# Transformer block with three attention variants, convolutional gated feed-forward and embedding gate

A Trainium2 kernel in Tile, and a series of changes to it. Each change is traced through the code, then its result is given.

The kernel normalises 512 tokens, projects them to queries, keys and values for eight head pairs of three attention kinds, applies the output projection, and then runs a convolutional gated feed-forward and a gated embedding term. Large matmuls split each fp32 operand into a high and a low F32R part and add three products in a PSUM bank. The main loop walks projection units called slots; `run` interleaves each unit's matmuls with generators that the table `T` assigns to slots, such as `qk_cols`, `scores` and `values`. Until `pe.pinned = False` TensorE keeps written order, while the other engines may be reordered except under `tc.manual_schedule` or `tc.keep_in_program_order`. Tracked reads and writes of tiles order the engines, and tags with a fixed number of slots bound how far any of them runs ahead.

## The kernel

This version passes the check below.

~~~python
from contextlib import ExitStack
import concourse.bass as bass
import concourse.tile as tile
from concourse import mybir
from concourse.masks import make_identity
from concourse._compat import with_exitstack
F32 = mybir.dt.float32
F32R = mybir.dt.float32r
BF16 = mybir.dt.bfloat16
AF = mybir.ActivationFunctionType
ALU = mybir.AluOpType
AX = mybir.AxisListType
P = 128
D = 1024
S = 512
NT = S // P
KD = D // P
HD = 64
FF = 2816
NF = FF // P
PLE = 256
EPS = 1e-6
NEG = -1e30
CLIP = 128
NREL = 2 * CLIP + 1
LAM0 = 0.2
SLOPES = [2.0 ** (-8.0 * (h + 1) / 4) for h in range(4)]
IN_COLS = 3590
@with_exitstack
def kernel_body(ctx: ExitStack, tc: tile.TileContext, x, p, ln_mix, w_in, qk_gain,
                             lam_params, subln_gain, fgate_bias, rel_bias, w_out, ln_ffn, w_up,
                             conv_w, conv_b, w_down, ln_ple, w_ple_gate, w_ple_proj, out):
    nc = tc.nc
    x = x[0]
    p = p[0, 0]
    out = out[0]
    w_in, w_out, w_up, w_down = w_in[0], w_out[0], w_up[0], w_down[0]
    w_ple_gate, w_ple_proj = w_ple_gate[0], w_ple_proj[0]
    def f32(ap):
        return ap.bitcast(F32)
    cp = ctx.enter_context(tc.tile_pool(name="cp", bufs=1))
    dp = ctx.enter_context(tc.tile_pool(name="dp", bufs=1, space=bass.MemoryType.DRAM))
    ps = ctx.enter_context(tc.tile_pool(name="ps", bufs=1, space=bass.MemoryType.PSUM))
    class PE:
        pinned = False
        def matmul(self, *a, **k):
            ins = nc.tensor.matmul(*a, **k)
            if self.pinned:
                tc.keep_in_program_order(ins)
        def transpose(self, *a, **k):
            ins = nc.tensor.transpose(*a, **k)
            if self.pinned:
                tc.keep_in_program_order(ins)
    pe = PE()
    def bank(tag, name):
        return ps.tile([P, 512], F32, tag=tag, bufs={"z": 2, "s": 2, "t": 3, "o": 1}[tag], name=name)
    h = cp.tile([P, NT, D], F32, tag="h", name="h")
    Th = [cp.tile([P, 4, S], F32R, tag=f"Th{g}", name=f"Th{g}") for g in range(2)]
    Tl = [cp.tile([P, 4, S], F32R, tag=f"Tl{g}", name=f"Tl{g}") for g in range(2)]
    ident = cp.tile([P, P], F32, tag="ident", name="ident")
    make_identity(nc, ident)
    nhalf = cp.tile([P, 8], F32, tag="nhalf", name="nhalf")
    nc.vector.memset(nhalf, -0.5)
    onec = cp.tile([P, 1], F32, tag="onec", name="onec")
    nc.vector.memset(onec, 1.0)
    rstd = cp.tile([P, NT, 4], F32, tag="rstd", name="rstd")
    WARM = 6
    cols0 = cp.tile([P, 104], F32, tag="cols0", name="cols0")
    cols1 = cp.tile([P, 96], F32, tag="cols1", name="cols1")
    def load_gain(pool, tag, rtag, bufs, vec, name):
        g = pool.tile([P, D], F32, tag=tag, bufs=bufs, name=name)
        row = pool.tile([1, D], F32, tag=rtag, bufs=bufs, name=name + "_row")
        nc.sync.dma_start(out=row, in_=vec.unsqueeze(0))
        nc.gpsimd.partition_broadcast(g, row)
        return g
    pi = ctx.enter_context(tc.tile_pool(name="pi", bufs=1))
    W = {"pool": pi, "n": 768, "raw": 4, "hi": 8, "lo": 8}
    def load_w(src_fn, nk, m, n, name, eng=nc.vector, gain=None, later=False):
        wp, we = W["pool"], W["n"]
        raw = wp.tile([P, we], F32, tag="wraw", bufs=W["raw"], name=f"{name}_r")
        for dst, src in src_fn(raw):
            nc.sync.dma_start(out=dst, in_=src)
        hi = wp.tile([P, we], F32R, tag="whi", bufs=W["hi"], name=f"{name}_h")
        lo = wp.tile([P, we], F32R, tag="wlo", bufs=W["lo"], name=f"{name}_l")
        hv, lv = (t[:, : nk * n].rearrange("p (k c) -> p k c", k=nk) for t in (hi, lo))
        rv = raw[:, : nk * m].rearrange("p (k c) -> p k c", k=nk)
        if later:
            def split():
                nc.scalar.copy(hv[:, :, :m], rv)
                eng.tensor_tensor(out=lv[:, :, :m], in0=rv, in1=f32(hv[:, :, :m]), op=ALU.subtract)
                return hv, lv
            return split
        if gain is not None and eng is nc.gpsimd:
            for k in range(nk):
                eng.tensor_scalar(rv[:, k], rv[:, k], gain[:, k : k + 1], 1.0, ALU.mult, ALU.mult)
        if gain is None or eng is nc.gpsimd:
            nc.scalar.copy(hv[:, :, :m], rv)
            eng.tensor_tensor(out=lv[:, :, :m], in0=rv, in1=f32(hv[:, :, :m]), op=ALU.subtract)
        else:
            for k in range(nk):
                hk, lk, rk = (v[:, k, :m] for v in (hv, lv, rv))
                nc.scalar.activation(hk, rk, AF.Copy, scale=gain[:, k : k + 1])
                nc.vector.scalar_tensor_tensor(lk, rk, gain[:, k : k + 1], f32(hk), ALU.mult, ALU.subtract)
        return hv, lv
    def load_rect(w, k0, nk, c0, ncol, name, eng=nc.vector, gain=None):
        rows = w[k0 * P : (k0 + nk) * P, c0 : c0 + ncol].rearrange("(k p) c -> p k c", p=P)
        return load_w(lambda raw: [(raw[:, : nk * ncol].rearrange("p (k c) -> p k c", k=nk), rows)],
                      nk, ncol, ncol, name, eng, gain)
    def mm3(acc, ah, al, bh, bl, first, last):
        pe.matmul(acc, ah, bh, start=first, stop=False)
        pe.matmul(acc, ah, bl, start=False, stop=False)
        pe.matmul(acc, al, bh, start=False, stop=last)
    def token_stats(t, src, junk):
        r = rstd[:, t, :]
        nc.scalar.activation(junk, src, AF.Square, accum_out=r[:, 0:1])
        nc.gpsimd.tensor_scalar(r[:, 1:2], r[:, 0:1], 1.0 / D, EPS, ALU.mult, ALU.add)
        nc.gpsimd.tensor_tensor(out=r[:, 2:3], in0=r[:, 1:2], in1=nhalf[:, 0:1], op=ALU.pow)
        nc.gpsimd.tensor_scalar(r[:, 3:4], r[:, 2:3], r[:, 2:3], 1.0 / HD, ALU.mult, ALU.mult)
    def split_cols(src, t, g, name, gain=None):
        pt = bank("t", f"{name}_t{t}_{g}")
        for k in range(4):
            pe.transpose(pt[:, k * P : (k + 1) * P], src[:, k * P : (k + 1) * P], ident)
        v = pt.rearrange("p (k c) -> p k c", k=4)
        dh = Th[g][:, :, t * P : (t + 1) * P]
        dl = Tl[g][:, :, t * P : (t + 1) * P]
        if gain is None:
            nc.scalar.copy(dh, v)
            nc.vector.tensor_tensor(out=dl, in0=v, in1=f32(dh), op=ALU.subtract)
            return
        gk = [gain[:, 4 * g + k : 4 * g + k + 1] for k in range(4)]
        for k in range(4):
            nc.scalar.activation(dh[:, k], v[:, k], AF.Copy, scale=gk[k])
        for k in range(4):
            nc.vector.scalar_tensor_tensor(dl[:, k], v[:, k], gk[k], f32(dh[:, k]), ALU.mult, ALU.subtract)
    def tcol(T, k, t):
        return T[k // 4][:, k % 4, t * P : (t + 1) * P]
    p1 = tc.tile_pool(name="p1", bufs=1, side="right")
    ap = p1.__enter__()
    oall = ap.tile([P, 6, S], F32, tag="oall", name="oall")
    def in_w(c0, stride, ngrp, extra, name, pool_kk=()):
        n = ngrp * P + extra
        m = ngrp * P
        res = []
        for kk in range(KD // 2):
            def fn(raw, kk=kk):
                v = raw[:, : 2 * m].rearrange("p (k g c) -> p k g c", k=2, g=ngrp)
                return [(v[:, k], bass.AP(w_in.tensor, w_in.offset + (2 * kk + k) * P * IN_COLS + c0,
                                          [[IN_COLS, P], [stride, ngrp], [1, P]])) for k in range(2)]
            def load(later=False, kk=kk, fn=fn):
                if later:
                    return load_w(fn, 2, m, n, f"{name}_{kk}", nc.vector, None, True)
                hi, lo = load_w(fn, 2, m, n, f"{name}_{kk}", nc.gpsimd if kk in pool_kk else nc.vector)
                if extra:
                    src = wfg[:, 2 * kk : 2 * kk + 2, :]
                    nc.scalar.copy(hi[:, :, m:n], src)
                    nc.vector.tensor_tensor(out=lo[:, :, m:n], in0=src, in1=f32(hi[:, :, m:n]), op=ALU.subtract)
                return hi, lo
            res.append(load)
        return res, n
    def load_x(t, c=slice(0, D)):
        nc.sync.dma_start(out=h[:, t, c], in_=x[t * P : (t + 1) * P, c])
    gmix = cp.tile([P, KD], F32, tag="gmix", name="gmix")
    gmix_r = oall[0:KD, 2, NREL : NREL + P]
    nc.scalar.dma_start(out=gmix_r, in_=ln_mix[0].rearrange("(k p) -> k p", p=P))
    nc.scalar.preload_act_table_set("natural_log_exp_and_others")
    first_w, _ = in_w(0, 512, 3, 0, "A0")
    load_x(0, slice(0, S))
    first_w = [first_w[0](True), load_x(0, slice(S, D)), *(w(True) for w in first_w[1:])]
    del first_w[1]
    for t in range(1, NT):
        load_x(t)
    pe.pinned = True
    wm = bank("t", "warm")
    for _ in range(WARM):
        pe.transpose(wm[:, 0:P], ident, ident)
    pe.transpose(wm[:, P : P + KD], gmix_r, ident[0:KD, 0:KD])
    nc.scalar.copy(gmix, wm[:, P : P + KD])
    def first_norm(t):
        for g in range(2):
            split_cols(h[:, t, g * S : (g + 1) * S], t, g, "n1", gmix)
            yield
        token_stats(t, h[:, t, :], ap.tile([P, D], BF16, tag="e3", bufs=2, name=f"n1_sq{t}"))
    with tc.manual_schedule(engines={mybir.EngineType.Activation, mybir.EngineType.DVE}):
        n0 = first_norm(0)
        next(n0)
        ws0 = [first_w[0]()]
        for _ in range(WARM):
            pe.transpose(wm[:, 0:P], ident, ident)
        next(n0)
        ws0 += [w() for w in first_w[1:]]
        for _ in n0:
            pass
    first_w = ws0
    rows0 = ap.tile([P, P], F32, tag="e0", bufs=2, name="rows0")
    rows1 = ap.tile([P, P], F32, tag="e0", bufs=2, name="rows1")
    nc.vector.memset(rows0, 0.0)
    nc.vector.memset(rows1, 0.0)
    tc.keep_in_program_order(nc.gpsimd.dma_start(out=rows0[0:6, :].rearrange("r (j c) -> r j c", j=2),
                        in_=bass.AP(qk_gain.tensor, qk_gain.offset, [[HD, 6], [0, 2], [1, HD]])))
    tc.keep_in_program_order(nc.gpsimd.dma_start(out=rows0[6:7, :].rearrange("r (j c) -> r j c", j=2),
                        in_=bass.AP(subln_gain.tensor, subln_gain.offset, [[HD, 1], [0, 2], [1, HD]])))
    tc.keep_in_program_order(nc.gpsimd.dma_start(out=rows0[8:96, :], in_=conv_w[0, 0:2].rearrange("w (f p) -> (w f) p", p=P)))
    tc.keep_in_program_order(nc.gpsimd.dma_start(out=rows0[96:104, :], in_=ln_ple[0].rearrange("(k p) -> k p", p=P)))
    tc.keep_in_program_order(nc.gpsimd.dma_start(out=rows1[8:52, :], in_=conv_w[0, 2].rearrange("(f p) -> f p", p=P)))
    tc.keep_in_program_order(nc.gpsimd.dma_start(out=rows1[52:96, :], in_=conv_b[0].rearrange("(f p) -> f p", p=P)))
    fgb = ap.tile([P, 6], F32, tag="fgb", name="fgb")
    tc.keep_in_program_order(nc.gpsimd.dma_start(out=fgb, in_=bass.AP(fgate_bias.tensor, fgate_bias.offset, [[0, P], [1, 6]])))
    lam_t = ap.tile([P, 4, HD], F32, tag="e1", bufs=2, name="lam_t")
    tc.keep_in_program_order(nc.gpsimd.dma_start(out=lam_t, in_=bass.AP(lam_params.tensor, lam_params.offset, [[0, P], [HD, 4], [1, HD]])))
    relt = oall[0:6, 2, 0:NREL]
    tc.keep_in_program_order(nc.gpsimd.dma_start(out=relt, in_=rel_bias[0]))
    gq = cp.tile([P, 8], F32, tag="gq", name="gq")
    def columns():
        pc = bank("t", "pc")
        pe.transpose(pc[:, 0:P], rows0, ident)
        pe.transpose(pc[:, P : 2 * P], rows1, ident)
        nc.vector.tensor_copy(cols0, pc[:, 0:104])
        nc.vector.tensor_copy(cols1, pc[:, P : P + 96])
        nc.gpsimd.tensor_scalar(gq[:, 0:6], cols0[:, 0:6], HD ** -0.5, 1.0, ALU.mult, ALU.mult)
        nc.gpsimd.tensor_scalar(gq[:, 6:7], cols0[:, 6:7], 1.0 - LAM0, 1.0, ALU.mult, ALU.mult)
        yield
    lam_p = ap.tile([P, 2, HD], F32, tag="e0", bufs=2, name="lam_p")
    nc.vector.tensor_tensor(out=lam_p[:, 0, :], in0=lam_t[:, 0, :], in1=lam_t[:, 1, :], op=ALU.mult)
    nc.vector.tensor_tensor(out=lam_p[:, 1, :], in0=lam_t[:, 2, :], in1=lam_t[:, 3, :], op=ALU.mult)
    lam_s = ap.tile([P, 4], F32, tag="lams", name="lam_s")
    nc.vector.tensor_reduce(out=lam_s[:, 0:2], in_=lam_p, axis=AX.X, op=ALU.add)
    nc.scalar.activation(lam_s[:, 2:4], lam_s[:, 0:2], AF.Exp)
    nlam = ap.tile([P, 1], F32, tag="nlam", name="nlam")
    nc.vector.tensor_tensor(out=nlam, in0=lam_s[:, 3:4], in1=lam_s[:, 2:3], op=ALU.subtract)
    nc.gpsimd.tensor_scalar(nlam, nlam, -LAM0, 1.0, ALU.add, ALU.mult)
    EU = 640
    rel_x = dp.tile([6, P, 640], F32, tag="rel_x", name="rel_x")
    def rel_tables():
        ec = ap.tile([6, EU - NREL], F32, tag="e2", bufs=2, name="ec")
        nc.vector.memset(ec, 0.0)
        nc.vector.tensor_scalar(ec, ec, relt[:, NREL - 1 : NREL], 1.0, ALU.add, ALU.mult)
        er = ap.tile([6, NREL], F32, tag="e2", bufs=2, name="er")
        rev = bass.AP(relt.tensor, relt.offset + NREL - 1, [relt.ap[0], [-1, NREL]])
        nc.vector.tensor_copy(er, rev)
        rel_d = dp.tile([6, EU], F32, tag="rel_d", name="rel_d")
        tc.keep_in_program_order(nc.scalar.dma_start(out=rel_d[:, : EU - NREL], in_=ec))
        tc.keep_in_program_order(nc.scalar.dma_start(out=rel_d[:, EU - NREL :], in_=er))
        tc.keep_in_program_order(nc.scalar.dma_start(out=rel_x, in_=bass.AP(rel_d.tensor, rel_d.offset, [[EU, 6], [0, P], [1, EU]])))
        yield
    dist = oall[:, 5, :]
    tc.keep_in_program_order(
        nc.gpsimd.iota(dist, [[-1, S]], base=384, channel_multiplier=1, allow_small_or_imprecise_dtypes=True))
    nc.vector.scalar_tensor_tensor(dist, dist, -1.0, dist, ALU.mult, ALU.max)
    bones = oall[:, 4, 0:P]
    nc.gpsimd.memset(bones, 0.0)
    nc.gpsimd.memset(bones[0:HD, 0:HD], 1.0)
    nc.gpsimd.memset(bones[HD:P, HD:P], 1.0)
    wfg = ap.tile([P, KD, 6], F32, tag="wfg", name="wfg")
    tc.keep_in_program_order(nc.gpsimd.dma_start(out=wfg, in_=w_in[:, 2432:2438].rearrange("(k p) c -> p k c", p=P)))
    fg = oall[:, 3, :].rearrange("p (t c) -> p t c", t=NT)
    nc.vector.memset(fg, 0.0)
    def qk_zn(z, zn, t, name):
        sq = ap.tile([P, 2 * P], F32, tag="sq", bufs=1, name=f"{name}_sq{t}")
        nc.scalar.activation(sq, z[:, 0 : 2 * P], AF.Square)
        rs = ap.tile([P, 8], F32, tag="rs", bufs=3, name=f"{name}_rs{t}")
        nc.vector.tensor_reduce(out=rs[:, 0:4], in_=sq.rearrange("p (g c) -> p g c", c=HD), axis=AX.X, op=ALU.add)
        nc.gpsimd.tensor_scalar(rs[:, 0:4], rs[:, 0:4], rstd[:, t, 3:4], EPS, ALU.mult, ALU.add)
        nc.gpsimd.tensor_tensor(out=rs[:, 4:8], in0=rs[:, 0:4], in1=nhalf[:, 0:4], op=ALU.pow)
        nc.vector.scalar_tensor_tensor(zn[:, t, :].rearrange("p (g c) -> p g c", c=HD),
                                       z[:, 0 : 2 * P].rearrange("p (g c) -> p g c", c=HD), rstd[:, t, 2:3],
                                       rs[:, 4:8].unsqueeze(2).broadcast_to([P, 4, HD]), ALU.mult, ALU.mult)
    def feature_cols(zn, j, name):
        pt = bank("t", f"{name}_p")
        for t in range(NT):
            pe.transpose(pt[:, t * P : (t + 1) * P], zn[:, t, j * P : (j + 1) * P], ident)
        return pt
    UP, DN = slice(0, HD), slice(HD, P)
    HALF = (UP, DN)
    KL = [[ap.tile([P, S], F32R, tag=f"kl{b}{i}", name=f"kl{b}{i}") for i in range(2)] for b in range(2)]
    KL_FREE = list(KL)
    def key_zeros():
        for b in range(2):
            for i in range(2):
                c = HALF[1 - i]
                tc.keep_in_program_order(nc.gpsimd.tensor_scalar(
                    KL[b][i][c, :], onec[c, :].broadcast_to([HD, S]), 0.0, 1.0, ALU.mult, ALU.mult))
        yield
    def move(dst, src):
        nc.gpsimd.tensor_scalar(dst, f32(src), 1.0, 1.0, ALU.mult, ALU.mult)
    def split_q(zn, g, name):
        pt = feature_cols(zn, 0, name)
        q0, q1 = (ap.tile([P, S], F32R, tag="q", bufs=4, name=f"{name}_q{i}") for i in range(2))
        lo = ap.tile([P, S], F32R, tag="ql", bufs=1, name=f"{name}_ql")
        nc.scalar.activation(q0, pt, AF.Identity, scale=g)
        nc.vector.scalar_tensor_tensor(lo, pt, g, f32(q0), ALU.mult, ALU.subtract)
        move(q1[DN], q0[DN])
        move(q0[DN], lo[UP])
        move(q1[UP], lo[DN])
        return q0, q1
    def split_k(zn, g, name):
        pt = feature_cols(zn, 1, name)
        k0, k1 = (ap.tile([P, S], F32R, tag="k", bufs=4, name=f"{name}_k{i}") for i in range(2))
        kl = KL_FREE.pop(0)
        nc.scalar.activation(k0, pt, AF.Identity, scale=g)
        for hh in range(2):
            c = HALF[hh]
            nc.vector.scalar_tensor_tensor(kl[hh][c, :], pt[c, :], g[c, :], f32(k0[c, :]), ALU.mult, ALU.subtract)
        move(k1[DN], k0[DN])
        move(k1[UP], k0[DN])
        move(k0[DN], k0[UP])
        return (k0, k1), kl
    GAIN = {"A": 0, "B": 2, "C": 4}
    V, QK, ZN = {}, {}, {}
    def project(ws, n, t, z, evac, prefetch):
        for k in range(KD):
            wh, wl = ws[k // 2]
            mm3(z[:, :n], tcol(Th, k, t), tcol(Tl, k, t), wh[:, k % 2, :], wl[:, k % 2, :], k == 0, k == KD - 1)
            if k < KD - 1:
                yield
        evac()
        for w in prefetch:
            w()
        yield
    def in_unit(pr, part, n, t, ws, prefetch):
        name = f"{pr}{'b' if part else ''}"
        if t == 0:
            ZN[pr, part] = ap.tile([P, NT, 2 * P], F32, tag="zn", bufs=2, name=f"{name}_zn")
            if part == 0:
                V[pr] = ap.tile([P, NT, 2 * P], F32R, tag="V", bufs=3, name=f"{pr}_V")
        z = bank("s" if pr == "A0" and t % 2 else "z", f"{name}_z{t}")
        def evac():
            if part == 0:
                v = V[pr]
                vh = bass.AP(v.tensor, v[:, t, :].offset, [v.ap[0], [192, 2], [1, HD]])
                zv = z[:, 2 * P : 3 * P].rearrange("p (g c) -> p g c", c=HD)
                nc.scalar.activation(vh, zv, AF.Copy, scale=rstd[:, t, 2:3])
                nc.vector.scalar_tensor_tensor(v[:, t, HD : HD + P].rearrange("p (g c) -> p g c", c=HD), zv,
                                               rstd[:, t, 2:3], f32(vh), ALU.mult, ALU.subtract)
            elif n > 2 * P:
                nc.vector.scalar_tensor_tensor(fg[:, t, 0:6], z[:, 2 * P : 2 * P + 6], rstd[:, t, 2:3], fgb,
                                               ALU.mult, ALU.add)
            qk_zn(z, ZN[pr, part], t, name)
        return project(ws, n, t, z, evac, prefetch)
    def qk_cols(pr, part):
        g = GAIN[pr[0]]
        zn = ZN[pr, part]
        q = split_q(zn, gq[:, g : g + 1], f"{pr}_q{part}")
        yield
        QK[pr, part] = (q, *split_k(zn, cols0[:, g + 1 : g + 2], f"{pr}_k{part}"))
        yield
    fk_d = dp.tile([6, S], F32, tag="fk_d", name="fk_d")
    fq = ap.tile([P, NT, 8], F32, tag="fq", name="fq")
    def forget_cumsum():
        xv = fg[:, :, 0:6]
        fa = ap.tile([P, NT, 6], F32, tag="fa", name="fa")
        nc.vector.scalar_tensor_tensor(fa, xv, -1.0, xv, ALU.mult, ALU.max)
        nc.scalar.activation(fa, fa, AF.Exp, scale=-1.0)
        nc.scalar.activation(fa, fa, AF.Ln, bias=onec)
        nc.vector.scalar_tensor_tensor(xv, xv, 0.0, fa, ALU.min, ALU.subtract)
        yield
        pf = bank("t", "pf")
        for t in range(NT):
            pe.transpose(pf[:, t * P : (t + 1) * P], fg[:, t, :], ident)
        fs = ap.tile([P, S], F32, tag="bias", bufs=3, name="fs")
        ones = ap.tile([P, S], F32, tag="bias", bufs=3, name="f_ones")
        nc.gpsimd.memset(ones, 1.0)
        nc.vector.tensor_tensor_scan(fs, ones, pf, 0.0, ALU.mult, ALU.add)
        nf = ap.tile([6, S], F32, tag="bias", bufs=3, name="nf")
        nc.vector.tensor_scalar(nf, fs[0:6, :], -1.0, 1.0, ALU.mult, ALU.mult)
        nc.sync.dma_start(out=fk_d, in_=nf)
        yield
        pq = bank("t", "pq")
        for t in range(NT):
            pe.transpose(pq[:, t * P : (t + 1) * P], fs[:, t * P : (t + 1) * P], ident)
        nc.vector.tensor_copy(fq[:, :, 0:6], pq.rearrange("p (t c) -> p t c", t=NT)[:, :, 0:6])
        yield
    ptc = [ap.tile([P, S], F32R, tag=f"ptc{b}", name=f"ptc{b}") for b in range(2)]
    for b in range(2):
        nc.scalar.activation(ptc[b][:, 0:P], ident, AF.Copy, scale=0.0)
    def head_bias(kind, hd):
        tb = ap.tile([P, S], F32, tag="bias", bufs=3, name=f"bias_{kind}{hd}")
        if kind == "A":
            nc.gpsimd.tensor_scalar(tb, dist, -SLOPES[hd], 1.0, ALU.mult, ALU.mult)
        elif kind == "C":
            src = bass.AP(rel_x.tensor, rel_x[hd].offset + P - 1, [[EU - 1, P], [1, S]])
            nc.sync.dma_start(out=tb, in_=src)
        else:
            nc.sync.dma_start(out=tb, in_=bass.AP(fk_d.tensor, fk_d[hd : hd + 1, :].offset, [[0, P], [1, S]]))
        if kind != "B":
            nc.gpsimd.memset(tb[0:HD, S - HD : S], NEG)
            return lambda qb: [(0, tb[:, S - (qb + 1) * P : S])]
        dg = ap.tile([P, S], F32, tag="fbias", bufs=2, name=f"dg_{hd}")
        nc.gpsimd.affine_select(dg.rearrange("p (b c) -> p b c", b=NT), tb.rearrange("p (b c) -> p b c", b=NT),
                                pattern=[[0, NT], [-1, P]], compare_op=ALU.is_ge, fill=NEG, base=0,
                                channel_multiplier=1)
        return lambda qb: ([(0, tb[:, : qb * P])] if qb else []) + [(qb * P, dg[:, qb * P : (qb + 1) * P])]
    def softmax_map(m, hh, qb, bias, rowb, name):
        L = (qb + 1) * P
        N = max(L, 256)
        q, k, kl = m[0][hh], m[1][hh], m[2]
        c = slice(qb * P, L)
        sp = bank("s", f"{name}_s")
        pe.matmul(sp[:, :N], q[:, c], k[:, :N], start=True, stop=False)
        pe.matmul(sp[:, :N], q[:, c], kl[hh][:, :N], start=False, stop=True)
        e = ap.tile([P, L], F32, tag=f"e{qb}", bufs=2, name=f"{name}_e")
        st = ap.tile([P, 4], F32, tag="st", bufs=12, name=f"{name}_st")
        init = 3.0e38
        for n, (c0, tab) in enumerate(bias):
            c = slice(c0, c0 + tab.shape[1])
            acc = st[:, 3 * n : 3 * n + 1]
            nc.vector.tensor_tensor_reduce(out=e[:, c], in0=sp[:, c], in1=tab, scale=-1.0, scalar=init,
                                           op0=ALU.add, op1=ALU.min, accum_out=acc)
            init = acc
        if rowb is not None:
            nc.vector.scalar_tensor_tensor(st[:, 0:1], init, rowb, rowb, ALU.subtract, ALU.add)
            init = st[:, 0:1]
        nc.scalar.activation(e, e, AF.Exp, scale=-1.0, bias=init, accum_out=st[:, 1:2])
        nc.vector.reciprocal(st[:, 2:3], st[:, 1:2])
        return e, st
    BIAS, PROB, PT, O, PTC_OF = {}, {}, {}, {}, []
    def scores(pr, hh, qbs):
        kind, i = pr[0], int(pr[1])
        hd = 2 * i + hh
        if (pr, hh) not in BIAS:
            BIAS[pr, hh] = head_bias(kind, hd)
            PROB[pr, hh] = []
        for qb in qbs:
            bq = BIAS[pr, hh](qb)
            rowb = fq[:, qb, hd : hd + 1] if kind == "B" else None
            e, st = softmax_map(QK[pr, 0], hh, qb, bq, rowb, f"{pr}_{hh}_{qb}")
            if kind == "A":
                yield
                e2, st2 = softmax_map(QK[pr, 1], hh, qb, bq, rowb, f"{pr}_{hh}_{qb}b")
                nc.gpsimd.tensor_scalar(e2, e2, st2[:, 2:3], nlam, ALU.mult, ALU.mult)
                nc.vector.scalar_tensor_tensor(e, e, st[:, 2:3], e2, ALU.mult, ALU.add)
            else:
                nc.gpsimd.tensor_scalar(e, e, st[:, 2:3], 1.0, ALU.mult, ALU.mult)
            PROB[pr, hh].append(e)
            if hh == 1 and qb == NT - 1:
                KL_FREE.extend(QK[pr, part][2] for part in range(2) if (pr, part) in QK)
            yield
    def prob_cols(pr, hh):
        probs = PROB[pr, hh]
        tiles = []
        for kb in range(2):
            n = (NT - kb) * P
            pt = bank("t", f"{pr}_{hh}_pt{kb}")
            for qb in range(kb, NT):
                pe.transpose(pt[:, (qb - kb) * P : (qb - kb + 1) * P], probs[qb][:, kb * P : (kb + 1) * P], ident)
            th = ap.tile([P, S], F32R, tag="pth", bufs=3, name=f"{pr}_{hh}_pth{kb}")
            tl = ap.tile([P, S], F32R, tag="ptl", bufs=3, name=f"{pr}_{hh}_ptl{kb}")
            nc.scalar.copy(th[:, :n], pt[:, :n])
            nc.vector.tensor_tensor(out=tl[:, :n], in0=pt[:, :n], in1=f32(th[:, :n]), op=ALU.subtract)
            tiles.append((th[:, :n], tl[:, :n]))
            yield
        assert not PTC_OF
        PTC_OF.append((pr, hh))
        pt = bank("t", f"{pr}_{hh}_ptc")
        pe.transpose(pt[:, P : 2 * P], probs[3][:, 3 * P : 4 * P], ident)
        pe.transpose(pt[:, 2 * P : 3 * P], probs[2][:, 2 * P : 3 * P], ident)
        pe.transpose(pt[:, 3 * P : 4 * P], probs[3][:, 2 * P : 3 * P], ident)
        th, tl = ptc
        nc.scalar.copy(th[:, P:], pt[:, P:])
        nc.vector.tensor_tensor(out=tl[:, P:], in0=pt[:, P:], in1=f32(th[:, P:]), op=ALU.subtract)
        tiles.append((th[:, 2 * P :], tl[:, 2 * P :]))
        tiles.append((th[:, : 2 * P], tl[:, : 2 * P]))
        PT[pr, hh] = tiles
        yield
    def values(pr, hh):
        if hh == 0:
            O[pr] = oall[:, pairs.index(pr) % 6, :]
        base = hh * HD
        po = bank("o", f"{pr}_{hh}_po")
        for kb in range(NT):
            off = min(kb, 2) * P
            v = V[pr][:, kb, hh * P : (hh + 1) * P]
            for j in range(2):
                pe.matmul(po[:, off:], v, PT[pr, hh][kb][j], start=kb == 0 and j == 0, stop=kb == 3 and j == 1)
            if kb % 2 == 1 and kb < 3:
                yield
        PTC_OF.remove((pr, hh))
        other = HD - base
        tmp = ap.tile([P, S], F32, tag="otmp", bufs=1, name=f"{pr}_{hh}_ot")
        nc.scalar.copy(tmp[base : base + HD, :], po[other : other + HD, :])
        nc.vector.tensor_tensor(out=O[pr][base : base + HD, :], in0=po[base : base + HD, :],
                                in1=tmp[base : base + HD, :], op=ALU.add)
        yield
    def subln(pr):
        o = O[pr]
        sq = ap.tile([P, S], F32, tag="otmp", bufs=1, name=f"{pr}_osq")
        nc.scalar.activation(sq, o, AF.Square)
        pm = bank("o", f"{pr}_pm")
        pe.matmul(pm, bones, sq, start=True, stop=True)
        mt = ap.tile([P, S], F32, tag="fbias", bufs=2, name=f"{pr}_mt")
        nc.vector.tensor_scalar(mt, pm, 1.0 / HD, EPS, ALU.mult, ALU.add)
        y = ap.tile([P, S], F32, tag="fbias", bufs=2, name=f"{pr}_y")
        nc.scalar.activation(y, mt, AF.Ln)
        nc.scalar.activation(y, y, AF.Exp, scale=-0.5)
        nc.vector.tensor_tensor(out=sq, in0=y, in1=y, op=ALU.mult)
        nc.vector.scalar_tensor_tensor(sq, sq, -0.5, mt, ALU.mult, ALU.mult)
        nc.vector.scalar_tensor_tensor(y, sq, 1.5, y, ALU.add, ALU.mult)
        nc.vector.scalar_tensor_tensor(o, o, gq[:, 6:7], y, ALU.mult, ALU.mult)
        yield
    def split_o(k0, k1, c, eng=nc.vector):
        g, ks = k0 // 4, slice(k0 % 4, (k1 - 1) % 4 + 1)
        o = oall[:, k0 % 6 : (k1 - 1) % 6 + 1, c]
        nc.scalar.copy(Th[g][:, ks, c], o)
        eng.tensor_tensor(out=Tl[g][:, ks, c], in0=o, in1=f32(Th[g][:, ks, c]), op=ALU.subtract)
    def out_unit(n, t, ks, wts, prefetch):
        acc = bank("s" if n and ks[0] else "z", f"wo_{ks[0]}_{n}_{t}")
        for k in ks:
            mm3(acc, tcol(Th, k, t), tcol(Tl, k, t), wts[k][0][:, 0], wts[k][1][:, 0], k == ks[0], k == ks[-1])
            if k != ks[-1]:
                yield
        hv = h[:, t, n * S : (n + 1) * S]
        nc.vector.tensor_tensor(out=hv, in0=hv, in1=acc, op=ALU.add)
        for w in prefetch:
            w()
        yield
    pairs = ["A0", "A1", "B0", "B1", "B2", "C0", "C1", "C2"]
    parts = []
    for i in range(2):
        parts.append((f"A{i}", 0, i * P, 512, 3, 0))
        parts.append((f"A{i}", 1, 256 + i * P, 512, 2, 6 if i == 0 else 0))
    for i in range(3):
        parts.append((f"B{i}", 0, 1280 + i * P, 384, 3, 0))
    for i in range(3):
        parts.append((f"C{i}", 0, 2438 + i * P, 384, 3, 0))
    steps = {}
    def at(slot, gen, *args, start=1):
        steps.setdefault(slot, []).append((start, gen, args))
    def run(fill, todo):
        todo = [(start, gen(*args)) for start, gen, args in todo]
        for j in range(8):
            next(fill, None)
            while todo and j >= todo[0][0]:
                try:
                    next(todo[0][1])
                    break
                except StopIteration:
                    todo.pop(0)
        for _ in fill:
            pass
        for _, g in todo:
            for _ in g:
                pass
    T = {
        "n1": (0, 6), "n2": (0, 7), "n3": (2, 2), "col": (4, 1), "kz": (3, 5), "A0a": (6, 2), "A0b": (9, 0), "fc": (9, 2),
        "A1a": (15, 0), "A1b": (17, 3), "rel": (11, 0), "A0s01": (10, 1), "A0s02": (11, 1), "A0p0": (12, 5), "A0s11": (12, 5),
        "A0v0": (14, 6), "A0s12": (14, 1), "A0p1": (15, 4), "A0v1": (16, 3), "A0n": (17, 0), "A1s01": (18, 3), "A1s02": (18, 7),
        "A1p0": (20, 6), "A1s11": (20, 7), "A1v0": (21, 7), "A1s12": (21, 4), "A1p1": (23, 3), "A1v1": (24, 2), "A1n": (27, 2),
        "B0a": (22, 0), "B0s0": (24, 1), "B0s1": (24, 0), "B0p0": (25, 1), "B0v0": (26, 0), "B0p1": (26, 1), "B0v1": (27, 1),
        "B1a": (24, 4), "B1s0": (25, 4), "B1s1": (26, 3), "B1p0": (27, 1), "B1v0": (28, 1), "B1p1": (28, 3), "B1v1": (29, 1),
        "B2a": (28, 7), "B2s0": (29, 1), "B2s1": (30, 1), "B2p0": (31, 2), "B2v0": (32, 1), "B2p1": (32, 1), "B2v1": (33, 1),
        "C0a": (32, 5), "C0s0": (33, 5), "C0s1": (34, 4), "C0p0": (34, 4), "C0v0": (35, 7), "C0p1": (36, 1), "C0v1": (36, 6),
        "C1a": (36, 3), "C1s0": (37, 5), "C1s1": (38, 4), "C1p0": (38, 6), "C1v0": (40, 1), "C1p1": (40, 2), "C1v1": (41, 1),
        "C2a": (40, 5), "C2s0": (41, 2), "C2s1": (42, 1), "C2p0": (43, 1), "C2v0": (44, 1), "C2p1": (44, 2), "C2v1": (45, 4),
        "wA0b": (0, 0), "wA1a": (1, 0), "wA1b": (1, 0), "wB0a": (1, 0), "wB1a": (0, 0), "wB2a": (1, 0), "wC0a": (2, 0),
        "wC1a": (0, 0), "wC2a": (0, 0),
    }
    def add(key, gen, *args):
        at(T[key][0], gen, *args, start=T[key][1])
    POOL_KK = ((), (3,), (1, 3), (1, 2, 3), range(4))
    for t in range(1, NT):
        add(f"n{t}", first_norm, t)
    add("col", columns)
    add("kz", key_zeros)
    add("A0a", qk_cols, "A0", 0)
    add("A0b", qk_cols, "A0", 1)
    add("fc", forget_cumsum)
    add("A1a", qk_cols, "A1", 0)
    add("A1b", qk_cols, "A1", 1)
    add("rel", rel_tables)
    for pr in ("A0", "A1"):
        add(pr + "s01", scores, pr, 0, (0, 1))
        add(pr + "s02", scores, pr, 0, (2, 3))
        add(pr + "p0", prob_cols, pr, 0)
        add(pr + "v0", values, pr, 0)
        add(pr + "s11", scores, pr, 1, (0, 1))
        add(pr + "s12", scores, pr, 1, (2, 3))
        add(pr + "p1", prob_cols, pr, 1)
        add(pr + "v1", values, pr, 1)
        add(pr + "n", subln, pr)
    for pr in ("B0", "B1", "B2", "C0", "C1", "C2"):
        add(pr + "v1", values, pr, 1)
    for pr in ("B0", "B1", "B2", "C0", "C1", "C2"):
        add(pr + "a", qk_cols, pr, 0)
        add(pr + "s0", scores, pr, 0, range(NT))
        add(pr + "s1", scores, pr, 1, range(NT))
        add(pr + "p0", prob_cols, pr, 0)
        add(pr + "v0", values, pr, 0)
        add(pr + "p1", prob_cols, pr, 1)
    for k in steps:
        steps[k].sort(key=lambda x: x[0])
    pe.pinned = True
    wo = {}
    def WO(k, n):
        return nc.gpsimd if n == 1 or k >= 6 else nc.vector
    def wo_load(k, n):
        def load():
            wo[k, n] = load_rect(w_out, k, 1, n * S, S, f"wo{k}_{n}", WO(k, n))
        return load
    slot = 0
    ws = first_w
    for j, (pr, part, c0, stride, ngrp, extra) in enumerate(parts):
        n = ngrp * P + extra
        nxt = []
        if j + 1 < len(parts):
            q = parts[j + 1]
            loads, _ = in_w(q[2], q[3], q[4], q[5], f"{q[0]}{'b' if q[1] else ''}", POOL_KK[T["w" + q[0] + "ab"[q[1]]][0]])
            pre = [[lambda f=f: nxt.append(f())] for f in loads]
        else:
            pre = [[wo_load(k, 0) for k in ks] for ks in ((0, 1), (2, 3), (4,), (5,))]
        for t in range(NT):
            run(in_unit(pr, part, n, t, ws, pre[t]), steps.get(slot, []))
            slot += 1
            if slot >= 37:
                c = slice((slot - 37) * P, (slot - 36) * P)
                split_o(0, 4, c)
                if slot < 40:
                    split_o(4, 5, c)
        ws = nxt
    split_o(4, 5, slice(3 * P, S))
    split_o(5, 6, slice(0, S))
    for n in range(2):
        for t in range(NT):
            wts = {k: wo[k, n] for k in range(6)}
            pre = []
            if n == 0:
                pre = [wo_load(k, 1) for k in ((0, 1), (2, 3), (4,), (5,))[t]]
            else:
                pre = [wo_load(6 + t // 2, t % 2)]
            if slot == T["C1v1"][0] + 1:
                split_o(6, 7, slice(0, S))
            run(out_unit(n, t, range(6), wts, pre), steps.get(slot, []))
            slot += 1
    split_o(7, 8, slice(0, S))
    def last_out(t):
        for n in range(2):
            for _ in out_unit(n, t, (6, 7), {k: wo[k, n] for k in (6, 7)}, []):
                pass
    p1.__exit__(None, None, None)
    mp = ctx.enter_context(tc.tile_pool(name="mp", bufs=1, side="right", reuse_waits="tile"))
    def mtmp(dt, m, name):
        return mp.tile([P, S * m], dt, tag="conv", bufs=6, name=name)
    pproj = mp.tile([P, NT, D], F32, tag="pproj", name="pproj")
    g_ffn = load_gain(mp, "gain", "gainrow", 1, ln_ffn[0], "g_ffn")
    HN = {}
    def ffn_norm(t):
        token_stats(t, h[:, t, :], mtmp(BF16, 2, f"n2_sq{t}"))
        HN[t] = []
        for g in range(2):
            c = slice(g * S, (g + 1) * S)
            hn = mtmp(F32, 1, f"n2_hn{t}_{g}")
            nc.vector.scalar_tensor_tensor(hn, h[:, t, c], rstd[:, t, 2:3], g_ffn[:, c], ALU.mult, ALU.mult)
            HN[t].append(hn)
    def ffn_cols(t):
        for g in range(2):
            split_cols(HN[t][g], t, g, "n2")
    pT, WPP = [], {}
    def ple_cols():
        pin = mp.tile([P, NT, PLE], F32, tag="pin", name="pin")
        nc.sync.dma_start(out=pin, in_=p.rearrange("(t p) c -> p t c", p=P))
        for k in range(2):
            pt = bank("t", f"pT{k}")
            for t in range(NT):
                pe.transpose(pt[:, t * P : (t + 1) * P], pin[:, t, k * P : (k + 1) * P], ident)
            th = mp.tile([P, S], F32R, tag=f"pTh{k}", name=f"pTh{k}")
            tl = mp.tile([P, S], F32R, tag=f"pTl{k}", name=f"pTl{k}")
            nc.scalar.copy(th, pt)
            nc.vector.tensor_tensor(out=tl, in0=pt, in1=f32(th), op=ALU.subtract)
            pT.append((th, tl))
    def ple_load(n):
        WPP[n] = [load_rect(w_ple_proj, k, 1, n * S, S, f"wpp{k}_{n}", nc.gpsimd) for k in range(2)]
    def ple_unit(n, t):
        acc = bank("zs"[t % 2], f"pp_{n}_{t}")
        for k in range(2):
            a, b = (o[:, t * P : (t + 1) * P] for o in pT[k])
            mm3(acc, a, b, WPP[n][k][0][:, 0], WPP[n][k][1][:, 0], k == 0, k == 1)
        nc.scalar.copy(pproj[:, t, n * S : (n + 1) * S], acc)
    U, UW = {}, {}
    def load_up(f):
        eng = nc.gpsimd if f == 0 else nc.vector
        w6 = [load_rect(w_up, 0, 6, c * P, P, f"wu{c}", eng) for c in (f, NF + f)]
        def fn(raw):
            v = raw[:, : 4 * P].rearrange("p (g k c) -> p g k c", g=2, k=2)
            return [(v[:, g], w_up[6 * P : 8 * P, c * P : (c + 1) * P].rearrange("(k p) c -> p k c", p=P))
                    for g, c in enumerate((f, NF + f))]
        w2 = load_w(fn, 4, P, P, f"wu{f}_2")
        for g, c in enumerate((f, NF + f)):
            UW[c] = [tuple(w[:, k] for w in w6[g]) for k in range(6)] + [tuple(w[:, 2 * g + k] for w in w2) for k in range(2)]
    def up_part(f, c):
        if f not in UW:
            load_up(f)
        if f not in U:
            U[f] = bank("z" if f < NF else "s", f"u{f}")
        for k in range(KD):
            hi, lo = UW[f][k]
            mm3(U[f][:, c], hi, lo, Th[k // 4][:, k % 4, c], Tl[k // 4][:, k % 4, c], k == 0, k == KD - 1)
    def conv(f):
        u = U[f]
        c = mp.tile([P, S], F32, tag="conv", bufs=6, name=f"c{f}")
        nc.scalar.activation(c, u, AF.Identity, scale=cols1[:, 8 + f : 9 + f], bias=cols1[:, 52 + f : 53 + f])
        nc.vector.scalar_tensor_tensor(c[:, 1:], u[:, : S - 1], cols0[:, 52 + f : 53 + f], c[:, 1:], ALU.mult, ALU.add)
        nc.vector.scalar_tensor_tensor(c[:, 2:], u[:, : S - 2], cols0[:, 8 + f : 9 + f], c[:, 2:], ALU.mult, ALU.add)
        return c
    def ff_half(fs, a, n=2):
        c = slice(a * S // n, (a + 1) * S // n)
        for f in fs:
            up_part(f, c)
            yield
            up_part(NF + f, c)
            yield
    def ff_act(f):
        cg, cv = conv(f), conv(NF + f)
        nc.scalar.activation(cg, cg, AF.Silu)
        nc.vector.tensor_tensor(out=cg, in0=cg, in1=cv, op=ALU.mult)
        gh = mp.tile([P, S], F32R, tag="gh", bufs=12, name=f"gh{f}")
        gl = mp.tile([P, S], F32R, tag="gl", bufs=12, name=f"gl{f}")
        nc.scalar.copy(gh, cg)
        nc.vector.tensor_tensor(out=gl, in0=cg, in1=f32(gh), op=ALU.subtract)
        gT[f] = (gh, gl)
    def down(fs, n, after=None):
        tail = len(fs) - 4
        accs = [bank("t" if t < 3 else "o", f"dn_{fs[0]}_{n}_{t}") for t in range(NT)]
        wts = []
        def mm(i, t):
            a, b = (g[:, t * P : (t + 1) * P] for g in gT[fs[i]])
            mm3(accs[t], a, b, *wts[i], i == 0, i == len(fs) - 1)
        for i in range(0, len(fs), 2):
            for j in range(2):
                hi, lo = load_rect(w_down, fs[i + j], 1, n * S, S, f"wd{fs[i + j]}_{n}")
                wts.append((hi[:, 0], lo[:, 0]))
                for t in range(NT if i < tail else 0):
                    mm(i + j, t)
        for t in range(NT):
            for i in range(tail, len(fs)):
                mm(i, t)
            hv = h[:, t, n * S : (n + 1) * S]
            nc.vector.tensor_tensor(out=hv, in0=hv, in1=accs[t], op=ALU.add)
            if after is not None:
                after(t)
    gT = {}
    ple_cols()
    ple_load(0)
    last_out(0)
    ffn_norm(0)
    last_out(1)
    ffn_norm(1)
    last_out(2)
    ffn_norm(2)
    ffn_cols(0)
    last_out(3)
    ffn_norm(3)
    ffn_cols(1)
    for t in range(NT):
        ple_unit(0, t)
    for j, _ in enumerate(ff_half((0, 1), 0)):
        if j in (0, 2):
            ffn_cols(2 + j // 2)
    for _ in ff_half((0, 1), 1):
        pass
    pe.pinned = False
    for f in (0, 1):
        ff_act(f)
    ple_load(1)
    for t in range(NT):
        ple_unit(1, t)
    for f in range(2, 12):
        for _ in ff_half((f,), 0, 1):
            pass
        ff_act(f)
    for n in range(2):
        down(list(range(12)), n)
    for f in range(12, NF):
        for _ in ff_half((f,), 0, 1):
            pass
        ff_act(f)
    down(list(range(12, NF)), 0)
    def ple_norm(t):
        token_stats(t, h[:, t, :], mtmp(BF16, 2, f"n3_sq{t}"))
    def after(t):
        ple_norm(t)
        if t > 0:
            split_cols(h[:, t - 1, S:], t - 1, 1, "n3")
    for t in range(NT):
        split_cols(h[:, t, 0:S], t, 0, "n3")
    WG = []
    def gate_load(n):
        WG.append([])
        for k in range(KD):
            hi, lo = load_rect(w_ple_gate, k, 1, n * S, S, f"wg{k}_{n}", gain=cols0[:, 96 + k : 97 + k])
            WG[n].append((hi[:, 0], lo[:, 0]))
    down(list(range(12, NF)), 1, after)
    for n in range(2):
        gate_load(n)
        for t in range(NT):
            acc = bank("z", f"pg_{n}_{t}")
            for k in range(KD):
                mm3(acc, tcol(Th, k, t), tcol(Tl, k, t), *WG[n][k], k == 0, k == KD - 1)
            if n == 0 and t == 0:
                split_cols(h[:, 3, S:], 3, 1, "n3")
            y = mp.tile([P, S], F32, tag="conv", bufs=6, name=f"y{n}_{t}")
            c = slice(n * S, (n + 1) * S)
            nc.scalar.activation(y, acc, AF.Sigmoid, scale=rstd[:, t, 2:3])
            nc.vector.tensor_tensor(out=y, in0=y, in1=pproj[:, t, c], op=ALU.mult)
            nc.vector.tensor_tensor(out=y, in0=y, in1=h[:, t, c], op=ALU.add)
            nc.sync.dma_start(out=out[t * P : (t + 1) * P, c], in_=y)
_INS = ['x', 'p', 'ln_mix', 'w_in', 'qk_gain', 'lam_params', 'subln_gain', 'fgate_bias', 'rel_bias',
        'w_out', 'ln_ffn', 'w_up', 'conv_w', 'conv_b', 'w_down', 'ln_ple', 'w_ple_gate', 'w_ple_proj']
_OUTS = [((1, 512, 1024), 'float32')]
def kernel(**inputs):
    import numpy as _np
    import concourse.bacc as _bacc
    import concourse.tile as _tile
    from concourse import mybir as _mybir
    from concourse.bass_utils import run_bass_kernel_spmd as _run
    nc = _bacc.Bacc("TRN2", target_bir_lowering=False, num_devices=1)
    arrays, args = {}, []
    for name in _INS:
        a = _np.ascontiguousarray(inputs[name])
        arrays[f"in_{name}_dram"] = a
        args.append(nc.dram_tensor(f"in_{name}_dram", a.shape, _mybir.dt.from_np(a.dtype), kind="ExternalInput").ap())
    for i, (shape, dtype) in enumerate(_OUTS):
        dt = _mybir.dt.from_np(_np.dtype(dtype))
        args.append(nc.dram_tensor(f"out_{i}_dram", shape, dt, kind="ExternalOutput").ap())
    with _tile.TileContext(nc, schedule_with_timeline_sim=True) as tc:
        kernel_body(tc, *args)
    r = _run(nc, [arrays], core_ids=[0])
    got = tuple(r.results[0][f"out_{i}_dram"] for i in range(len(_OUTS)))
    return got[0]
~~~

## The check

Each version is built for the chip and then run in the instruction-level simulator with its race detector on. The run must end, and the outputs must be finite and agree with the reference within bounds. A version can fail by a data race (a PSUM bank conflict among them), a semaphore race, a deadlock, NaN or inf, wrong values, a read of memory that it has not written, or a refusal by the build. The simulator fills memory that was never written with NaN and refuses most reads of bytes that still belong to an earlier tile. Tile gives a tile its slot at its first write; tiles of one tag take their slots in the order in which the code first writes them, while other ready work may be reordered; a deadlock over slots is found when the kernel is built.

## Change 1, to the kernel above

~~~diff
--- before.py
+++ after.py
@@ -175,6 +175,15 @@
         pe.transpose(wm[:, 0:P], ident, ident)
     pe.transpose(wm[:, P : P + KD], gmix_r, ident[0:KD, 0:KD])
     nc.scalar.copy(gmix, wm[:, P : P + KD])
+    UP, DN = slice(0, HD), slice(HD, P)
+    HALF = (UP, DN)
+    KL = [[ap.tile([P, S], F32R, tag=f"kl{b}{i}", name=f"kl{b}{i}") for i in range(2)] for b in range(2)]
+    KL_FREE = list(KL)
+    for b in range(2):
+        for i in range(2):
+            c = HALF[1 - i]
+            tc.keep_in_program_order(nc.gpsimd.tensor_scalar(
+                KL[b][i][c, :], onec[c, :].broadcast_to([HD, S]), 0.0, 1.0, ALU.mult, ALU.mult))
     def first_norm(t):
         for g in range(2):
             split_cols(h[:, t, g * S : (g + 1) * S], t, g, "n1", gmix)
~~~

The change adds, before first_norm, definitions of UP, DN, HALF, KL and KL_FREE and a loop on gpsimd that zeroes one half of each KL tile; the later definitions and key_zeros remain. Two things are to be checked: whether each first kl{b}{i} tile gives up its one slot before the second of that tag is written, and whether split_k and softmax_map use the tiles that key_zeros fills.

The early loop makes four gpsimd writes, `KL[b][i][c, :]` with `c = HALF[1 - i]`, each reading only `onec`. Both `KL` and `KL_FREE` are bound again before `key_zeros` is defined, so no later line reaches the first four tiles. Each has one accessor, its own write, and is released when that write completes. Tag `kl{b}{i}` has one slot. Its second tile is first written by `key_zeros` in slot 3, and both sets of writes pass through `tc.keep_in_program_order` on gpsimd. The slot is therefore given up without waiting on any later line.

`key_zeros` and `split_k` look their names up when they run in the main loop, after the second binding. `key_zeros` fills `HALF[1 - i]` of the second tiles. `split_k` pops the same tiles from `KL_FREE`, from slot 6 on, and writes `HALF[hh]`, the opposite half. `softmax_map` receives that pair through `QK`, first at slot 10, so all 128 partitions of `kl[hh][:, :N]` are written and belong to the tile being read. Recycling through `KL_FREE` rewrites only `HALF[hh]`, so the zeros stay.

Verdict: it passes the check.

Result: the version passed the check.

## Change 2, to the kernel above

~~~diff
--- before.py
+++ after.py
@@ -559,7 +559,6 @@
     for t in range(1, NT):
         add(f"n{t}", first_norm, t)
     add("col", columns)
-    add("kz", key_zeros)
     add("A0a", qk_cols, "A0", 0)
     add("A0b", qk_cols, "A0", 1)
     add("fc", forget_cumsum)
~~~

The change removes the line that schedules key_zeros among the steps, leaving the function and its "kz" entry in T in place. Two things are to be checked: whether every half of each KL tile is written before softmax_map's second matmul reads kl[hh][:, :N], and whether the remaining add calls and the run loop work without a "kz" step.

`split_k` is the one remaining writer of the `KL` tiles. For `hh` 0 it writes `kl[0]` on `UP`, partitions 0 to 63; for `hh` 1 it writes `kl[1]` on `DN`. The opposite half, `HALF[1 - i]`, is written only inside `key_zeros`, and a generator never handed to `run` nor stepped anywhere else executes none of its lines. At slot 6 `A0a` pops `KL[0]`. At slot 10 `A0s01` calls `softmax_map` with `hh` 0 and `qb` 0, so `kl[hh]` is the tile kl00 and `N` is 256. The second matmul reads `kl[hh][:, :N]` on 128 partitions, and partitions 64 to 127 were never written.

The Trainium skill's page "TensorE: Matmul & The Clock Gate" defines a matmul as `lhsT.T @ rhs`, so those rows enter every score. `move(q0[DN], lo[UP])` has put non-zero low parts opposite them, so on a chip whatever those bytes hold would enter the scores.

`add` looks `T` up by key, so the unused `"kz"` entry does nothing. Slot 3 held only that step, and `steps.get(slot, [])` gives `run` an empty list. The schedule works; the read of kl00 does not.

Verdict: it reads memory that it has not written, or goes out of bounds.

Result: the version read memory that it had not written, or went out of bounds.

~~~text
RuntimeError: Attempt to read data for sbuf tensor kl00_206 (id: 41) accessed memory that's partially uninitialized
~~~

## Change 3, on top of change 1

~~~diff
--- before.py
+++ after.py
@@ -189,16 +189,17 @@
             split_cols(h[:, t, g * S : (g + 1) * S], t, g, "n1", gmix)
             yield
         token_stats(t, h[:, t, :], ap.tile([P, D], BF16, tag="e3", bufs=2, name=f"n1_sq{t}"))
-    with tc.manual_schedule(engines={mybir.EngineType.Activation, mybir.EngineType.DVE}):
-        n0 = first_norm(0)
-        next(n0)
-        ws0 = [first_w[0]()]
-        for _ in range(WARM):
-            pe.transpose(wm[:, 0:P], ident, ident)
-        next(n0)
-        ws0 += [w() for w in first_w[1:]]
-        for _ in n0:
-            pass
+    given = tc.manual_schedule(engines={mybir.EngineType.Activation, mybir.EngineType.DVE})
+    given.__enter__()
+    n0 = first_norm(0)
+    next(n0)
+    ws0 = [first_w[0]()]
+    for _ in range(WARM):
+        pe.transpose(wm[:, 0:P], ident, ident)
+    next(n0)
+    ws0 += [w() for w in first_w[1:]]
+    for _ in n0:
+        pass
     first_w = ws0
     rows0 = ap.tile([P, P], F32, tag="e0", bufs=2, name="rows0")
     rows1 = ap.tile([P, P], F32, tag="e0", bufs=2, name="rows1")
@@ -219,6 +220,7 @@
     relt = oall[0:6, 2, 0:NREL]
     tc.keep_in_program_order(nc.gpsimd.dma_start(out=relt, in_=rel_bias[0]))
     gq = cp.tile([P, 8], F32, tag="gq", name="gq")
+    nlam = ap.tile([P, 1], F32, tag="nlam", name="nlam")
     def columns():
         pc = bank("t", "pc")
         pe.transpose(pc[:, 0:P], rows0, ident)
@@ -227,16 +229,15 @@
         nc.vector.tensor_copy(cols1, pc[:, P : P + 96])
         nc.gpsimd.tensor_scalar(gq[:, 0:6], cols0[:, 0:6], HD ** -0.5, 1.0, ALU.mult, ALU.mult)
         nc.gpsimd.tensor_scalar(gq[:, 6:7], cols0[:, 6:7], 1.0 - LAM0, 1.0, ALU.mult, ALU.mult)
-        yield
-    lam_p = ap.tile([P, 2, HD], F32, tag="e0", bufs=2, name="lam_p")
-    nc.vector.tensor_tensor(out=lam_p[:, 0, :], in0=lam_t[:, 0, :], in1=lam_t[:, 1, :], op=ALU.mult)
-    nc.vector.tensor_tensor(out=lam_p[:, 1, :], in0=lam_t[:, 2, :], in1=lam_t[:, 3, :], op=ALU.mult)
-    lam_s = ap.tile([P, 4], F32, tag="lams", name="lam_s")
-    nc.vector.tensor_reduce(out=lam_s[:, 0:2], in_=lam_p, axis=AX.X, op=ALU.add)
-    nc.scalar.activation(lam_s[:, 2:4], lam_s[:, 0:2], AF.Exp)
-    nlam = ap.tile([P, 1], F32, tag="nlam", name="nlam")
-    nc.vector.tensor_tensor(out=nlam, in0=lam_s[:, 3:4], in1=lam_s[:, 2:3], op=ALU.subtract)
-    nc.gpsimd.tensor_scalar(nlam, nlam, -LAM0, 1.0, ALU.add, ALU.mult)
+        lam_p = ap.tile([P, 2, HD], F32, tag="e0", bufs=2, name="lam_p")
+        nc.vector.tensor_tensor(out=lam_p[:, 0, :], in0=lam_t[:, 0, :], in1=lam_t[:, 1, :], op=ALU.mult)
+        nc.vector.tensor_tensor(out=lam_p[:, 1, :], in0=lam_t[:, 2, :], in1=lam_t[:, 3, :], op=ALU.mult)
+        lam_s = ap.tile([P, 4], F32, tag="lams", name="lam_s")
+        nc.vector.tensor_reduce(out=lam_s[:, 0:2], in_=lam_p, axis=AX.X, op=ALU.add)
+        nc.scalar.activation(lam_s[:, 2:4], lam_s[:, 0:2], AF.Exp)
+        nc.vector.tensor_tensor(out=nlam, in0=lam_s[:, 3:4], in1=lam_s[:, 2:3], op=ALU.subtract)
+        nc.gpsimd.tensor_scalar(nlam, nlam, -LAM0, 1.0, ALU.add, ALU.mult)
+        yield
     EU = 640
     rel_x = dp.tile([6, P, 640], F32, tag="rel_x", name="rel_x")
     def rel_tables():
@@ -268,7 +269,7 @@
         nc.scalar.activation(sq, z[:, 0 : 2 * P], AF.Square)
         rs = ap.tile([P, 8], F32, tag="rs", bufs=3, name=f"{name}_rs{t}")
         nc.vector.tensor_reduce(out=rs[:, 0:4], in_=sq.rearrange("p (g c) -> p g c", c=HD), axis=AX.X, op=ALU.add)
-        nc.gpsimd.tensor_scalar(rs[:, 0:4], rs[:, 0:4], rstd[:, t, 3:4], EPS, ALU.mult, ALU.add)
+        nc.vector.tensor_scalar(rs[:, 0:4], rs[:, 0:4], rstd[:, t, 3:4], EPS, ALU.mult, ALU.add)
         nc.gpsimd.tensor_tensor(out=rs[:, 4:8], in0=rs[:, 0:4], in1=nhalf[:, 0:4], op=ALU.pow)
         nc.vector.scalar_tensor_tensor(zn[:, t, :].rearrange("p (g c) -> p g c", c=HD),
                                        z[:, 0 : 2 * P].rearrange("p (g c) -> p g c", c=HD), rstd[:, t, 2:3],
@@ -278,17 +279,6 @@
         for t in range(NT):
             pe.transpose(pt[:, t * P : (t + 1) * P], zn[:, t, j * P : (j + 1) * P], ident)
         return pt
-    UP, DN = slice(0, HD), slice(HD, P)
-    HALF = (UP, DN)
-    KL = [[ap.tile([P, S], F32R, tag=f"kl{b}{i}", name=f"kl{b}{i}") for i in range(2)] for b in range(2)]
-    KL_FREE = list(KL)
-    def key_zeros():
-        for b in range(2):
-            for i in range(2):
-                c = HALF[1 - i]
-                tc.keep_in_program_order(nc.gpsimd.tensor_scalar(
-                    KL[b][i][c, :], onec[c, :].broadcast_to([HD, S]), 0.0, 1.0, ALU.mult, ALU.mult))
-        yield
     def move(dst, src):
         nc.gpsimd.tensor_scalar(dst, f32(src), 1.0, 1.0, ALU.mult, ALU.mult)
     def split_q(zn, g, name):
@@ -549,7 +539,7 @@
             for _ in g:
                 pass
     T = {
-        "n1": (0, 6), "n2": (0, 7), "n3": (2, 2), "col": (4, 1), "kz": (3, 5), "A0a": (6, 2), "A0b": (9, 0), "fc": (9, 2),
+        "n1": (0, 6), "n2": (0, 7), "n3": (2, 2), "col": (4, 1), "A0a": (6, 2), "A0b": (9, 0), "fc": (9, 2),
         "A1a": (15, 0), "A1b": (17, 3), "rel": (11, 0), "A0s01": (10, 1), "A0s02": (11, 1), "A0p0": (12, 5), "A0s11": (12, 5),
         "A0v0": (14, 6), "A0s12": (14, 1), "A0p1": (15, 4), "A0v1": (16, 3), "A0n": (17, 0), "A1s01": (18, 3), "A1s02": (18, 7),
         "A1p0": (20, 6), "A1s11": (20, 7), "A1v0": (21, 7), "A1s12": (21, 4), "A1p1": (23, 3), "A1v1": (24, 2), "A1n": (27, 2),
@@ -568,7 +558,6 @@
     for t in range(1, NT):
         add(f"n{t}", first_norm, t)
     add("col", columns)
-    add("kz", key_zeros)
     add("A0a", qk_cols, "A0", 0)
     add("A0b", qk_cols, "A0", 1)
     add("fc", forget_cumsum)
@@ -618,6 +607,8 @@
         for t in range(NT):
             run(in_unit(pr, part, n, t, ws, pre[t]), steps.get(slot, []))
             slot += 1
+            if slot == 4:
+                given.__exit__(None, None, None)
             if slot >= 37:
                 c = slice((slot - 37) * P, (slot - 36) * P)
                 split_o(0, 4, c)
~~~

The change keeps Activation and DVE in written order through the first four slots, moves the lam_p computation into columns, drops key_zeros and the second KL, and moves one qk_zn operation to vector. Two things are to be checked: whether every Activation and DVE instruction in that stretch waits only on work that can finish before it, and whether lam_p's e0 slot is free once columns has transposed rows0 and rows1.

Until `slot == 4`, ACT and DVE get the first norm, the `A0` splits, memsets, the `dist` update (behind the pinned iota), the `ptc` zeros, and units 0 to 3 with the other norms and the `A0b` splits. Unit t's evacuation reads `rstd[:, t, 2:3]`; `token_stats` for t = 0 stands before the loop, for 1 and 2 in slot 0, for 3 in slot 2, each ahead of its evacuation. In `qk_zn` DVE waits on the gpsimd pow, which waits on the vector `tensor_scalar` written before it. Each norm's "t" bank is read by the split written directly after its transposes, and the warm bank is last used before the loop, so three banks suffice. The four `A0b` raws take slots of `A0` raws already split, and eight `whi` slots hold both sets. `rs` and `sq` slots return through reads in earlier units. Every wait points to an earlier line.

`rows0` and `rows1` fill both `e0` slots. In slot 4, after the exit, `columns` transposes both and only then writes `lam_p`. Those transposes, the last readers, need the row DMAs and a "t" bank, nothing from `lam_p`, so its slot comes free. `scores` reads `nlam` from slot 10. The single `KL` set gets zeros from the early loop and its other halves from `split_k`.

Verdict: it passes the check.

Result: the version passed the check.

## Change 4, on top of change 3

~~~diff
--- before.py
+++ after.py
@@ -189,7 +189,7 @@
             split_cols(h[:, t, g * S : (g + 1) * S], t, g, "n1", gmix)
             yield
         token_stats(t, h[:, t, :], ap.tile([P, D], BF16, tag="e3", bufs=2, name=f"n1_sq{t}"))
-    given = tc.manual_schedule(engines={mybir.EngineType.Activation, mybir.EngineType.DVE})
+    given = tc.manual_schedule(engines={mybir.EngineType.Activation, mybir.EngineType.DVE, mybir.EngineType.Pool})
     given.__enter__()
     n0 = first_norm(0)
     next(n0)
@@ -220,7 +220,6 @@
     relt = oall[0:6, 2, 0:NREL]
     tc.keep_in_program_order(nc.gpsimd.dma_start(out=relt, in_=rel_bias[0]))
     gq = cp.tile([P, 8], F32, tag="gq", name="gq")
-    nlam = ap.tile([P, 1], F32, tag="nlam", name="nlam")
     def columns():
         pc = bank("t", "pc")
         pe.transpose(pc[:, 0:P], rows0, ident)
@@ -229,15 +228,16 @@
         nc.vector.tensor_copy(cols1, pc[:, P : P + 96])
         nc.gpsimd.tensor_scalar(gq[:, 0:6], cols0[:, 0:6], HD ** -0.5, 1.0, ALU.mult, ALU.mult)
         nc.gpsimd.tensor_scalar(gq[:, 6:7], cols0[:, 6:7], 1.0 - LAM0, 1.0, ALU.mult, ALU.mult)
-        lam_p = ap.tile([P, 2, HD], F32, tag="e0", bufs=2, name="lam_p")
-        nc.vector.tensor_tensor(out=lam_p[:, 0, :], in0=lam_t[:, 0, :], in1=lam_t[:, 1, :], op=ALU.mult)
-        nc.vector.tensor_tensor(out=lam_p[:, 1, :], in0=lam_t[:, 2, :], in1=lam_t[:, 3, :], op=ALU.mult)
-        lam_s = ap.tile([P, 4], F32, tag="lams", name="lam_s")
-        nc.vector.tensor_reduce(out=lam_s[:, 0:2], in_=lam_p, axis=AX.X, op=ALU.add)
-        nc.scalar.activation(lam_s[:, 2:4], lam_s[:, 0:2], AF.Exp)
-        nc.vector.tensor_tensor(out=nlam, in0=lam_s[:, 3:4], in1=lam_s[:, 2:3], op=ALU.subtract)
-        nc.gpsimd.tensor_scalar(nlam, nlam, -LAM0, 1.0, ALU.add, ALU.mult)
-        yield
+        yield
+    lam_p = ap.tile([P, 2, HD], F32, tag="e0", bufs=2, name="lam_p")
+    nc.vector.tensor_tensor(out=lam_p[:, 0, :], in0=lam_t[:, 0, :], in1=lam_t[:, 1, :], op=ALU.mult)
+    nc.vector.tensor_tensor(out=lam_p[:, 1, :], in0=lam_t[:, 2, :], in1=lam_t[:, 3, :], op=ALU.mult)
+    lam_s = ap.tile([P, 4], F32, tag="lams", name="lam_s")
+    nc.vector.tensor_reduce(out=lam_s[:, 0:2], in_=lam_p, axis=AX.X, op=ALU.add)
+    nc.scalar.activation(lam_s[:, 2:4], lam_s[:, 0:2], AF.Exp)
+    nlam = ap.tile([P, 1], F32, tag="nlam", name="nlam")
+    nc.vector.tensor_tensor(out=nlam, in0=lam_s[:, 3:4], in1=lam_s[:, 2:3], op=ALU.subtract)
+    nc.gpsimd.tensor_scalar(nlam, nlam, -LAM0, 1.0, ALU.add, ALU.mult)
     EU = 640
     rel_x = dp.tile([6, P, 640], F32, tag="rel_x", name="rel_x")
     def rel_tables():
~~~

The change adds Pool to the engines kept in written order until slot 4 and moves the lam_p to nlam computation out of columns to the code before the main loop. Two things are to be checked: whether lam_p can obtain an e0 slot, given rows0 and rows1, when DVE's written order reaches it, and whether Pool's instructions in that stretch wait only on work able to finish earlier.

`rows0` and `rows1` hold the two slots of `e0`, and their last readers are the transposes in `columns`, run in slot 4. The first write of `lam_p`, a DVE `tensor_tensor`, now stands before the main loop, where DVE keeps written order. It waits for an `e0` slot, and every later DVE instruction of the stretch waits behind it. ACT stops too, at the `AF.Exp` that needs `lam_s`.

In slot 0 TensorE transposes into the three "t" banks for token block 1, halves 0 and 1, and block 2, half 0. Their copies and subtractions are written after `lam_p`, so none of the three banks is released. Block 2, half 1 needs a fourth bank, and TensorE, pinned to written order, stops there. The transposes of `columns` lie behind it, so `rows0` and `rows1` are never released: the circle closes. The `A0b` splits are stuck likewise, so four unsplit raws hold all of `wraw` and the first `A1` load waits.

Pool's own instructions wait only on earlier-written work. Pool stalls at the `nlam` `tensor_scalar`, behind the stopped DVE subtract, and is not needed for the circle.

Verdict: it deadlocks.

Result: the version deadlocked.

~~~text
DeadlockException: Deadlock detected!
Tile A1_0_r_528 (needed by I-529, InstDMACopy from kernel.py::82) is waiting for a slot of tag 'wraw' of pool 'pi' (bufs=4); all of that tag's slots are held by A0b_0_r_268, A0b_1_r_360, A0b_2_r_434, A0b_3_r_477.
Tile n1_t2_1_308 (needed by I-309, InstMatmult from kernel.py::51) is waiting for a slot of tag 't' of pool 'ps' (bufs=3); all of that tag's slots are held by n1_t1_0_243, n1_t1_1_277, n1_t2_0_295.
Tile lam_p_195 (needed by I-196, InstTensorTensor from kernel.py::233) is waiting for a slot of tag 'e0' of pool 'p1' (bufs=2); all of that tag's slots are held by rows0_179, rows1_180.
If the tiles on a line above must be live at the same time, raise bufs= for their tag or give some of them another tag.
  line 822, in kernel: with _tile.TileContext(nc, schedule_with_timeline_sim=True) as tc:
~~~

## Change 5, on top of change 3

~~~diff
--- before.py
+++ after.py
@@ -269,7 +269,7 @@
         nc.scalar.activation(sq, z[:, 0 : 2 * P], AF.Square)
         rs = ap.tile([P, 8], F32, tag="rs", bufs=3, name=f"{name}_rs{t}")
         nc.vector.tensor_reduce(out=rs[:, 0:4], in_=sq.rearrange("p (g c) -> p g c", c=HD), axis=AX.X, op=ALU.add)
-        nc.vector.tensor_scalar(rs[:, 0:4], rs[:, 0:4], rstd[:, t, 3:4], EPS, ALU.mult, ALU.add)
+        nc.gpsimd.tensor_scalar(rs[:, 0:4], rs[:, 0:4], rstd[:, t, 3:4], EPS, ALU.mult, ALU.add)
         nc.gpsimd.tensor_tensor(out=rs[:, 4:8], in0=rs[:, 0:4], in1=nhalf[:, 0:4], op=ALU.pow)
         nc.vector.scalar_tensor_tensor(zn[:, t, :].rearrange("p (g c) -> p g c", c=HD),
                                        z[:, 0 : 2 * P].rearrange("p (g c) -> p g c", c=HD), rstd[:, t, 2:3],
~~~

The change moves the tensor_scalar that scales rs[:, 0:4] and adds EPS in qk_zn from vector to gpsimd. Two things are to be checked: whether the waits between DVE, held in written order until slot 4, and Pool form no cycle through rs, and whether the pow into rs[:, 4:8] reads rs[:, 0:4] only after the scaled values have landed.

Unit t's chain in `qk_zn` is the ACT square, the DVE `tensor_reduce` into `rs[:, 0:4]`, two gpsimd operations, and the DVE write of `zn`. DVE in written order therefore waits on gpsimd through `rs` once per unit. The first gpsimd operation waits on the reduce, which DVE has issued before, and on `rstd[:, t, 3:4]`, which `token_stats` made from an ACT Square written earlier. Pool is not in the `engines` set, and its pinned instructions (the `KL` zeros, the DMAs, the iota) need only `onec`, the row memsets or fresh tiles. `rs` has three slots, so unit 3 takes unit 0's after that unit's `zn` write, also earlier on DVE. No wait leads forward, and no cycle passes through `rs`.

The `tensor_scalar` writes `rs[:, 0:4]` in place and the pow reads exactly those bytes, so a tracked read-after-write orders them. Both cover all 128 partitions. The Trainium skill's "GPSIMD Engine Reference" gives core k partitions 16k to 16k+15 of every instruction, so each core reads only values it wrote itself. The `zn` write then waits on the pow.

Verdict: it passes the check.

Result: the version passed the check.

## Change 6, on top of change 3

~~~diff
--- before.py
+++ after.py
@@ -607,7 +607,7 @@
         for t in range(NT):
             run(in_unit(pr, part, n, t, ws, pre[t]), steps.get(slot, []))
             slot += 1
-            if slot == 4:
+            if slot == 5:
                 given.__exit__(None, None, None)
             if slot >= 37:
                 c = slice((slot - 37) * P, (slot - 36) * P)
~~~

The change closes the manual schedule given after the fifth slot instead of the fourth, so that slot 4's Activation and DVE instructions also keep their written order. Two things are to be checked: whether lam_p, written in columns at slot 4, gets an e0 slot from work ahead of it, and whether the evacuation and weight splits of slot 4 wait only on instructions able to finish earlier.

In slot 4 `columns` starts at step 1: it transposes `rows0` and `rows1`, copies `cols0` and `cols1` on DVE, and then writes `lam_p`. The transposes are the last readers of both `e0` slots and stand ahead of `lam_p`. They need the row DMAs, whose memsets come before the loop, and a "t" bank, whose holders from norms 2 and 3 were split in slots 0 and 2. Pinned TensorE first finishes two steps of the unit's matmuls, which use `A0b` weights split in slots 0 to 3. None of this lies behind `lam_p` on DVE, so its slot arrives.

The evacuation comes at the unit's eighth step. Its "z" bank comes from the two banks evacuated in slots 0 and 2. `fgb`, `fg` and `rstd[:, 0, 2:3]` come from lines before the loop, `zn` has a second slot, and `sq` was last read by slot 3's reduce. The prefetch of `A1`'s first weights takes a `wraw` slot whose `A0b` tile was split in slot 0. It also takes ninth `whi` and `wlo` tiles, returned by the `A0` matmuls of slots 0 to 3. Every wait points backwards.

Verdict: it passes the check.

Result: the version passed the check.
